# A change to a kernel

A Trainium2 kernel in raw Bass. Each change is traced through the code before it is run; then its result is given, and at the end why.

## The inputs

From the reference program:

~~~python
D_MODEL = 1024
BATCH = 1
SEQ = 512
DEPTH = 1
GRID_W = 64
CTX_LEN = 256
N_HEADS = 8
QK_NOPE_DIM = 64
QK_ROPE_DIM = 32
V_HEAD_DIM = 64
Q_LORA_RANK = 384
KV_LORA_RANK = 256
ROPE_THETA = 10000.0
CONV_DIM = 512
CONV_WIDTH = 3
D_FF = 2816
Q_BLOCK = 128
EPS = 1e-6
ATTN_DIM = N_HEADS * V_HEAD_DIM
KV_END = KV_LORA_RANK
KR_END = KV_END + QK_ROPE_DIM
Q_END = KR_END + Q_LORA_RANK
CX_END = Q_END + CONV_DIM
CB_END = CX_END + CONV_DIM
CC_END = CB_END + CONV_DIM
GA_END = CC_END + D_MODEL
GC_END = GA_END + D_MODEL
IN_COLS = GC_END
kernel_name = 'hybrid_mla_shortconv_convffn_dit_block'
_drawn_inputs = setup_inputs
def setup_inputs(seed: int = 0) -> dict:
    key = jax.random.key(seed)
    ks = jax.random.split(key, 24)
    L, D = DEPTH, D_MODEL
    def nrm(k, shape, fan_in, gain=1.0):
        return jax.random.normal(k, shape, jnp.float32) * (gain * fan_in ** -0.5)
    def norm_gain(k, shape):
        return 1.0 + 0.05 * jax.random.normal(k, shape, jnp.float32)
    def bias(k, shape):
        return 0.02 * jax.random.normal(k, shape, jnp.float32)
    return {
        'x': jax.random.normal(ks[0], (BATCH, SEQ, D), jnp.float32),
        'c': jax.random.normal(ks[1], (BATCH, D), jnp.float32),
        'ctx': jax.random.normal(ks[2], (BATCH, CTX_LEN, D), jnp.float32),
        'c_ctx': jax.random.normal(ks[3], (D,), jnp.float32),
        'w_ada': nrm(ks[4], (L, D, 6 * D), D, 0.5),
        'b_ada': bias(ks[5], (L, 6 * D)),
        'norm1_g': norm_gain(ks[6], (L, D)),
        'w_in': nrm(ks[7], (L, D, IN_COLS), D),
        'q_norm_g': norm_gain(ks[8], (L, Q_LORA_RANK)),
        'kv_norm_g': norm_gain(ks[9], (L, KV_LORA_RANK)),
        'w_uq': nrm(ks[10], (L, Q_LORA_RANK, N_HEADS * (QK_NOPE_DIM + QK_ROPE_DIM)), Q_LORA_RANK),
        'w_ukv': nrm(ks[11], (L, KV_LORA_RANK, N_HEADS * (QK_NOPE_DIM + V_HEAD_DIM)), KV_LORA_RANK),
        'conv_w': nrm(ks[12], (L, CONV_WIDTH, CONV_DIM), CONV_WIDTH),
        'conv_b': bias(ks[13], (L, CONV_DIM)),
        'w_attn_out': nrm(ks[14], (L, ATTN_DIM, D), ATTN_DIM),
        'w_conv_out': nrm(ks[15], (L, CONV_DIM, D), CONV_DIM),
        'w_o': nrm(ks[16], (L, D, D), D),
        'norm2_g': norm_gain(ks[17], (L, D)),
        'w_up': nrm(ks[18], (L, D, 2 * D_FF), D),
        'ffn_conv_w': nrm(ks[19], (L, CONV_WIDTH, 2 * D_FF), CONV_WIDTH),
        'ffn_conv_b': bias(ks[20], (L, 2 * D_FF)),
        'w_down': nrm(ks[21], (L, D_FF, D), D_FF),
        'final_g': norm_gain(ks[22], (D,)),
    }
def setup_inputs(seed=0):
    import zlib
    import numpy as np
    out = dict(_drawn_inputs(seed))
    spreads = {}
    factors = {'ctx': 8.0,
     'c_ctx': 4.159,
     'norm1_g': 3.045,
     'q_norm_g': 8.0,
     'kv_norm_g': 8.0,
     'w_uq': 4.16,
     'conv_b': 26.147,
     'norm2_g': 3.579,
     'ffn_conv_b': 8.0}
    for name, (base, spread) in spreads.items():
        noise = np.random.default_rng([zlib.crc32(name.encode()), seed]).standard_normal(out[name].shape)
        drawn = base * np.exp(spread * noise) if base else spread * noise
        out[name] = __import__('jax').numpy.asarray(drawn.astype(out[name].dtype))
    for name, factor in factors.items():
        out[name] = (out[name] * factor).astype(out[name].dtype)
    return out
~~~

## The kernel

This version passes the check below. Parts that the changes do not touch are left out, as marked.

~~~python
from contextlib import ExitStack
import numpy as np
import concourse.bass as bass
from concourse import mybir
F32 = mybir.dt.float32
F32R = mybir.dt.float32r
ACT = mybir.ActivationFunctionType
ALU = mybir.AluOpType
AX = mybir.AxisListType
P = 128
D = 1024
T = 512
C = 256
K = T + C
GRID_W = 64
HEADS = 8
NOPE, ROPE, VDIM = 64, 32, 64
QK = NOPE + ROPE
QR, KVR = 384, 256
CONV = 512
FF = 2816
EPS = 1e-6
THETA = 10000.0
KV_END = KVR
KR_END = KV_END + ROPE
Q_END = KR_END + QR
CX_END = Q_END + CONV
CB_END = CX_END + CONV
CC_END = CB_END + CONV
GA_END = CC_END + D
DT = D // P
QT, KVT, CT, FT = QR // P, KVR // P, CONV // P, FF // P
TT, CTT, KT = T // P, C // P, K // P
SCALE = float(QK) ** -0.5
SLOTS = 4
UNIT = 1024
BANK = 512
R_C, R_CC, R_BADA, R_N1, R_N2, R_FG = 0, 8, 16, 64, 72, 80
R_QG = 88
R_KVG = R_QG + QT
R_CB = R_KVG + KVT
R_CW = R_CB + CT
R_END0 = R_CW + 3 * CT
R_FW = P
R_FB = R_FW + 6 * FT
R_END = R_FB + 2 * FT
U_ADA = 0
U_Q = U_ADA + 2 * DT
U_KV = U_Q + QT
U_KR = U_KV + KVT
U_UQ = U_KR + 1
U_V = U_UQ + HEADS // 2
U_N = U_V + 1
U_CONV = U_N + 1
U_MERGE = U_CONV + 3 * CT
U_O = U_MERGE + 3 * DT
U_UP = U_O + DT
U_DOWN = U_UP + 2 * FT
U_ALL = U_DOWN + FT
CONV_SPLITS = (8, 14, 20, 26)
def build(nc, x, c, ctx, c_ctx, w_ada, b_ada, norm1_g, w_in, q_norm_g, kv_norm_g, w_uq, w_ukv, conv_w,
          conv_b, w_attn_out, w_conv_out, w_o, norm2_g, w_up, ffn_conv_w, ffn_conv_b, w_down, final_g,
          rope_tab, out):
    stack = ExitStack()
    with stack:
        def sem(name):
            return stack.enter_context(nc.semaphore(name))
        def sb(name, shape, dt=F32, scope=stack):
            return scope.enter_context(nc.sbuf_tensor(name, shape, dt))
# ... lines 70 to 74 left out
        work = sb("work", [P, 6, T])
        tab = sb("tab", [P, T])
        ident = sb("ident", [P, P])
        ones = sb("ones", [P, P])
# ... lines 79 to 84 left out
        small = sb("small", [P, 32])
# ... lines 86 to 96 left out
        qhi = sb("qhi", [P, HEADS, T], F32R, scope=att)
        qlo = sb("qlo", [P, HEADS, T], F32R, scope=att)
# ... lines 99 to 104 left out
        pthi = sb("pthi", [P, KT, T], F32R, scope=att)
        ptlo = sb("ptlo", [P, KT, T], F32R, scope=att)
        ckhi = sb("ckhi", [P, KVT, K], F32R, scope=att)
        cklo = sb("cklo", [P, KVT, K], F32R, scope=att)
        khi = sb("khi", [P, 2, K], F32R, scope=att)
        klo = sb("klo", [P, 2, K], F32R, scope=att)
        vs = sb("vs", [P, KT, HEADS, 2 * VDIM], F32R, scope=att)
# ... lines 112 to 114 left out
        prob = sb("prob", [P, 2, K], scope=att)
# ... lines 116 to 142 left out
        ps = stack.enter_context(nc.psum_tensor("ps", [P, 8, BANK], F32))
        def wide(bank):
            return ps[:, bank:bank + 2, :].rearrange("p b n -> p (b n)")[:, 0:K]
        raw_loaded = [sem(f"raw_loaded{s}") for s in range(SLOTS)]
        w_hi, w_lo, w_used = sem("w_hi"), sem("w_lo"), sem("w_used")
        S = {}
        def s(name):
            if name not in S:
                S[name] = sem(name)
            return S[name]
        def wait(e, semaphore, value):
            if not (isinstance(value, int) and value <= 0):
                e.wait_ge(semaphore, value)
        def col(t, at):
            return t[:, bass.ds(at, 1)] if not isinstance(at, int) else t[:, at:at + 1]
        def at1(t, i):
            if isinstance(i, int):
                return t[:, i, :]
            return t[:, bass.ds(i, 1), :].rearrange("p a n -> p (a n)")
        def rows_of(w, k0, k1, c0, n):
            cols = w[:, c0:c0 + n] if isinstance(c0, int) else w[:, bass.ds(c0, n)]
            return cols.rearrange("(k p) n -> p k n", p=P)[:, k0:k1, :]
        def load(sp, u, slot, pieces):
            wait(sp, w_lo, u - SLOTS + 1)
            if not isinstance(u, int):
                sp.sem_inc(s("load_turn"), 1)
            for dst, src in pieces:
                sp.dma_start(dst, src).then_inc(raw_loaded[slot], 16)
        def column_tile(slot, w, c0, kt=DT):
            view = raw[:, slot, 0:kt * P].rearrange("p (k n) -> p k n", n=P)
            h = kt // 2
            return [(view[:, 0:h, :], rows_of(w, 0, h, c0, P)), (view[:, h:kt, :], rows_of(w, h, kt, c0, P))]
        def merge_tile(slot, d):
            view = raw[:, slot, :].rearrange("p (k n) -> p k n", n=P)
            return [(view[:, 0:CT, :], rows_of(w_attn_out, 0, CT, d * P, P)),
                    (view[:, CT:2 * CT, :], rows_of(w_conv_out, 0, CT, d * P, P))]
        def down_tile(slot, k):
            r = w_down[k * P:(k + 1) * P, :] if isinstance(k, int) else w_down[bass.ds(k * P, P), :]
            return [(raw[:, slot, 0:512], r[:, 0:512]), (raw[:, slot, 512:1024], r[:, 512:1024])]
        def arrived(e, u, slot):
            e.wait_ge(raw_loaded[slot], 32 * ((u - slot) // SLOTS + 1) if isinstance(u, int) else (u - slot) * 8 + 32)
        def plain(t, slot, n=UNIT):
            return [t[:, slot, 0:n]]
        def headed_raw(slot, g):
            v = raw[:, slot, 0:g * QK].rearrange("p (g n) -> p g n", n=QK)
            r = v[:, :, NOPE:QK].rearrange("p g (a h j) -> p g a h j", a=2, h=2)
            return [v, r[:, :, :, 1, :], r[:, :, :, 0, :]]
        def headed(t, slot, g):
            v = t[:, slot, 0:g * P].rearrange("p (g n) -> p g n", n=P)
            r = v[:, :, QK:P].rearrange("p g (a h j) -> p g a h j", a=2, h=2)
            return [v[:, :, 0:QK], r[:, :, :, 0, :], r[:, :, :, 1, :]]
        def views(u, slot):
            if isinstance(u, int) and u == U_KR:
                return headed_raw(slot, DT), headed(whi, slot, DT), headed(wlo, slot, DT)
            if isinstance(u, int) and U_UQ <= u < U_UQ + 4:
                return headed_raw(slot, 2 * QT), headed(whi, slot, 2 * QT), headed(wlo, slot, 2 * QT)
            return plain(raw, slot), plain(whi, slot), plain(wlo, slot)
        def split_hi(act, u, slot):
            arrived(act, u, slot)
            wait(act, w_used, u - SLOTS + 1)
            rv, hv, _ = views(u, slot)
            for n, (r, h) in enumerate(zip(rv, hv)):
                ins = nc.scalar.activation(h, r, ACT.Copy)
            ins.then_inc(w_hi, 1)
        def split_lo(e, u, slot, engine=None):
            e.wait_ge(w_hi, u + 1)
            rv, hv, lv = views(u, slot)
            for r, h, l in zip(rv, hv, lv):
                ins = (engine or nc.gpsimd).tensor_tensor(out=l, in0=r, in1=h.bitcast(F32), op=ALU.subtract)
            ins.then_inc(w_lo, 1)
        def used(e, u):
            e.wait_ge(w_used, u + 1)
        def query_ready(e, h):
            if h % 2 == 0:
                e.wait_ge(s("q_ps"), h // 2 + 1)
            else:
                used(e, U_UQ + h // 2)
        def keys_ready(e, pair, part):
            if (pair, part) == (HEADS // 2 - 1, 1):
                used(e, U_N)
            else:
                e.wait_ge(s("k_ps"), 2 * pair + part + 1)
        flat = work[:].rearrange("p a n -> p (a n)")
        sqk = [flat[:, m * K:(m + 1) * K] for m in range(2)]
        def qval(h):
            return (work[:, 3, :], qtmp[:])[h % 2]
        def probs(g):
            if g % 4 < 2:
                return prob[:, g % 4, :]
            return flat[:, 2 * T + (g % 4 - 2) * K:2 * T + (g % 4 - 1) * K]
        def neg_max(g):
            return small[:, 14 + g % 4:15 + g % 4]
        def exp_sum(g):
            return small[:, 18 + g % 4:19 + g % 4]
        def inv_sum(g):
            return small[:, 22 + g % 4:23 + g % 4]
        G = flat[:, 0:3 * P].rearrange("p (g n) -> p g n", n=P)
        def tile_of(t, slot, k, n=P):
            return t[:, slot, k * n:(k + 1) * n]
        def mm3(pe, o, l, r, start, stop):
            pe.matmul(o, l[0], r[0], start=start, stop=False)
            pe.matmul(o, l[0], r[1], start=False, stop=False)
            return pe.matmul(o, l[1], r[0], start=False, stop=stop)
        def project(pe, o, slot, hi, lo, kt=DT, k0=0, start=True, stop=True):
            for k in range(kt):
                last = mm3(pe, o, (tile_of(whi, slot, k0 + k), tile_of(wlo, slot, k0 + k)),
                           (hi[:, k, :], lo[:, k, :]), start and k == 0, stop and k == kt - 1)
            return last
# ... lines 251 to 259 left out
        def _(sp):
# ... lines 261 to 283 left out
            def load_ada2(n, k, g):
                wait(sp, s("ada2_used"), n - 1)
                if not isinstance(n, int):
                    sp.sem_inc(s("load_turn"), 1)
                rows = w_ada[k * P:(k + 1) * P, :] if isinstance(k, int) else w_ada[bass.ds(k * P, P), :]
                sp.dma_start(ada2[:, g % 2, :], rows[:, (2 + g) * D:(3 + g) * D]).then_inc(s(f"ada2_loaded{g % 2}"), 16)
            for j in range(CT):
                for n, end in enumerate((Q_END, CB_END, CX_END)):
                    u = U_CONV + 3 * j + n
                    load(sp, u, u % SLOTS, column_tile(u % SLOTS, w_in, end + j * P))
                    if (j, n) in ((2, 1), (3, 1)):
                        if j == 2:
                            sp.wait_ge(s("pv_ps"), HEADS)
                        for m in range(2):
                            load_ada2(2 * (j - 2) + m, 0, 2 * (j - 2) + m)
            def merge_loads(i):
                for n in range(12):
                    dd, what = n // 3, n % 3
                    d = 4 * i + dd
                    u = U_MERGE + 12 * i + n
                    slot = n % SLOTS
                    load(sp, u, slot, merge_tile(slot, d) if what == 2 else
                         column_tile(slot, w_in, (CC_END, GA_END)[what] + d * P))
                    load_ada2(4 + 12 * i + n, 1 + 3 * i + n // 4, n % 4)
# ... lines 308 to 332 left out
        def _(pool):
            nc.gpsimd.memset(ident[:], 0.0).then_inc(s("consts"), 1)
            nc.gpsimd.memset(ones[:], 1.0).then_inc(s("consts"), 1)
            nc.gpsimd.memset(eps[:], EPS).then_inc(s("consts"), 1)
            pool.wait_ge(s("consts"), 3)
            nc.gpsimd.affine_select(out=ident[:], in_=ident[:], compare_op=ALU.not_equal, fill=1.0, base=0,
                                    pattern=[[-1, P]], channel_multiplier=1).then_inc(s("consts"), 1)
            nc.gpsimd.memset(chl[:].bitcast(F32), 0.0).then_inc(s("chl_zero"), 1)
            pool.wait_ge(s("mods1"), 8)
            for n in range(2 * DT):
                k, (lo, hi, g, m) = n % DT, ((0, T, 0, mod), (T, K, 1, modc))[n // DT]
                wait(pool, s("h_lo"), n - 1)
                nc.gpsimd.tensor_scalar(ht[:, n % 2, lo:hi], xnT[:, k, lo:hi], gain[:, g, k:k + 1],
                                        m[:, k:k + 1], ALU.mult, ALU.add).then_inc(s("h_t"), 1)
                if n == 4:
                    pool.wait_ge(w_lo, U_Q)
                if n in (4, 8, 11, 14):
                    split_lo(pool, U_Q + (4, 8, 11, 14).index(n), (U_Q + (4, 8, 11, 14).index(n)) % SLOTS)
            for u in range(U_Q + 4, U_CONV):
                split_lo(pool, u, u % SLOTS)
            for g in range(HEADS * TT):
                pool.wait_ge(s("rsum"), g + 1)
                nc.gpsimd.tensor_scalar(probs(g), probs(g), inv_sum(g), None, ALU.mult).then_inc(s("p_norm"), 1)
                if g - 1 in CONV_SPLITS:
                    n = CONV_SPLITS.index(g - 1)
                    split_lo(pool, U_CONV + n, n)
            for u in range(U_CONV + 4, U_MERGE):
                split_lo(pool, u, u % SLOTS)
            with pool.Fori(0, (U_DOWN - U_MERGE) // 4) as i:
                for n in range(4):
                    split_lo(pool, U_MERGE + 4 * i + n, n)
            with pool.Fori(0, FT // 4) as i:
# ... lines 365 to 369 left out
        def _(act):
            def rows_to(g, r0, a, n):
                act.dma_start(G[r0:r0 + n, g, :], a).then_inc(s("prm_loaded" if g == 0 else "prm_ffn_loaded"), 16)
            rows_to(0, R_C, c.rearrange("a (r n) -> (a r) n", n=P), 8)
            rows_to(0, R_CC, c_ctx.rearrange("(r n) -> r n", n=P), 8)
# ... lines 375 to 398 left out
            def xT_copy(t):
                act.wait_ge(s("xT_ps"), t + 1)
                nc.scalar.activation(xnT[:, 4:8, t * P:(t + 1) * P], ps[:, 5 + 2 * (t % 2), :]
                                     .rearrange("p (k n) -> p k n", n=P), ACT.Copy).then_inc(s("xT_act"), 1)
# ... lines 403 to 434 left out
            for m in range(KVT):
# ... lines 436 to 439 left out
                if m == 0:
                    for mm in range(QT):
                        act.wait_ge(s("cq_t"), mm + 1)
                        nc.scalar.activation(cqhi[:, mm, :], cqraw[:, mm, :], ACT.Copy).then_inc(s("cq_hi"), 1)
            split_hi(act, U_UQ + 3, (U_UQ + 3) % SLOTS)
            act.wait_ge(s("kstat_ps"), 1)
            nc.scalar.activation(sqk[1], wide(2), ACT.Sqrt, bias=eps[:, 0:1], scale=1.0 / KVR).then_inc(s("k_rms"), 1)
            for h in range(HEADS):
                query_ready(act, h)
                wait(act, s("q_lo"), h - 1)
                nc.scalar.activation(qval(h)[0:NOPE, :], ps[0:NOPE, 4 + h % 4, :], ACT.Copy, scale=SCALE).then_inc(s("q_nope"), 1)
                act.wait_ge(s("q_rope"), 3 * h + 3)
                act.wait_ge(s("q_nope"), h + 1)
                nc.scalar.activation(qhi[0:QK, h, :], qval(h)[0:QK, :], ACT.Copy).then_inc(s("q_hi"), 1)
                if h in (1, 3):
                    split_hi(act, U_V + h // 2, (U_V + h // 2) % SLOTS)
                if h == 3:
                    for m in range(KVT):
                        act.wait_ge(s("ck_t"), m + 1)
                        nc.scalar.activation(ckhi[:, m, :], ckraw[:, m, :], ACT.Copy).then_inc(s("ck_hi"), 1)
            for kt in range(KT):
                if kt < KT - 1:
                    act.wait_ge(s("v_ps"), kt + 1)
                else:
                    used(act, U_V)
                nc.scalar.activation(vs[:, kt, :, 0:VDIM], ps[:, kt % 4, :].rearrange("p (h n) -> p h n", n=VDIM),
                                     ACT.Copy).then_inc(s("v_hi"), 1)
            def keys_hi(pair, part):
                lo, hi = ((0, T), (T, K))[part]
                keys_ready(act, pair, part)
                wait(act, s("s_ps"), 8 * pair)
                for b in range(2):
                    nc.scalar.activation(khi[0:NOPE, b, lo:hi], ps[b * NOPE:(b + 1) * NOPE, 6, 0:hi - lo],
                                         ACT.Copy).then_inc(s("k_hi"), 1)
            keys_hi(0, 0)
            keys_hi(0, 1)
            def exps(g):
                act.wait_ge(s("nmax"), g + 1)
                wait(act, s("t_ps"), g - 3)
                nc.scalar.activation(probs(g), wide(2 * (g % 2)), ACT.Exp, bias=neg_max(g), scale=1.0,
                                     accum_out=exp_sum(g)).then_inc(s("p_exp"), 1)
            def output_hi(h):
                r = slice((h % 2) * VDIM, (h % 2 + 1) * VDIM)
                act.wait_ge(s("pv_ps"), h + 1)
                wait(act, s("o_sum"), h)
                nc.scalar.activation(work[r, 0, :], ps[VDIM:P, 7, :], ACT.Copy).then_inc(s("o_part"), 1)
                act.wait_ge(s("o_sum"), h + 1)
                nc.scalar.activation(qhi[r, h // 2 * 2, :], work[r, 1, :], ACT.Copy).then_inc(s("o_hi"), 1)
            exps(0)
            exps(1)
            for g in range(HEADS * TT):
                h, t = g // TT, g % TT
                if g + 2 < HEADS * TT:
                    exps(g + 2)
                new_keys = h % 2 == 1 and t == 1 and h < HEADS - 1
                if new_keys:
                    keys_hi((h + 1) // 2, 0)
                if t == 0 and h >= 1:
                    output_hi(h - 1)
                act.wait_ge(s("t_ps"), g + 1)
                nc.scalar.activation(pthi[:, :, t * P:(t + 1) * P], wide(4).rearrange("p (k n) -> p k n", n=P),
                                     ACT.Copy).then_inc(s("pt_hi"), 1)
                if new_keys:
                    keys_hi((h + 1) // 2, 1)
                if g in CONV_SPLITS:
                    n = CONV_SPLITS.index(g)
                    split_hi(act, U_CONV + n, n)
            output_hi(HEADS - 1)
            for j in range(CT):
                cx, y = work[:, 3 * (j % 2), :], work[:, 3 * (j % 2) + 2, :]
                used(act, U_CONV + 3 * j)
                wait(act, s("z_lo"), j - 1)
                if j == 0:
                    act.wait_ge(s("o_lo"), HEADS)
                nc.scalar.activation(cx, ps[:, 3 * (j % 2), :], ACT.Copy).then_inc(s("c_x"), 1)
                split_hi(act, U_CONV + 3 * j + 4, (3 * j + 4) % SLOTS)
                act.wait_ge(s("c_prod"), j + 1)
# ... lines 517 to 519 left out
                act.wait_ge(s("c_z"), j + 1)
                nc.scalar.activation(zhi[:, j, :], work[:, 3 * (j % 2), :], ACT.Copy).then_inc(s("z_hi"), 1)
                split_hi(act, U_CONV + 3 * j + 6, (3 * j + 6) % SLOTS)
            def merge_hi(i, first):
# ... lines 524 to 600 left out
        def _(dve):
# ... lines 602 to 605 left out
            def xT_copy(t):
                dve.wait_ge(s("xT_ps"), t + 1)
                nc.vector.tensor_copy(xnT[:, 0:4, t * P:(t + 1) * P], ps[:, 4 + 2 * (t % 2), :]
                                      .rearrange("p (k n) -> p k n", n=P)).then_inc(s("xT_dve"), 1)
# ... lines 610 to 673 left out
            def value_lo(kt):
                dve.wait_ge(s("v_hi"), kt + 1)
                nc.vector.tensor_tensor(out=vs[:, kt, :, VDIM:], in0=ps[:, kt % 4, :].rearrange("p (h n) -> p h n", n=VDIM),
                                        in1=vs[:, kt, :, 0:VDIM].bitcast(F32), op=ALU.subtract).then_inc(s("v_lo"), 1)
            for h in range(HEADS):
# ... lines 679 to 681 left out
                for n, (r, at) in enumerate(((r1, NOPE), (r2, QK))):
                    nc.vector.scalar_tensor_tensor(out=r, in0=ps[at:at + ROPE, 4 + h % 4, :], scalar=SCALE, in1=tab[at:at + ROPE, :],
                                                   op0=ALU.mult, op1=ALU.mult).then_inc(s("q_rope"), 1)
                dve.wait_ge(s("q_rope"), 3 * h + 2)
                wait(dve, s("q_lo"), h - 1)
                nc.vector.tensor_tensor(out=qval(h)[NOPE:QK, :], in0=r1, in1=r2, op=ALU.add).then_inc(s("q_rope"), 1)
                dve.wait_ge(s("q_hi"), h + 1)
                nc.vector.tensor_tensor(out=qlo[0:QK, h, :], in0=qval(h)[0:QK, :], in1=qhi[0:QK, h, :].bitcast(F32),
                                        op=ALU.subtract).then_inc(s("q_lo"), 1)
                if h == 1:
                    dve.wait_ge(s("k_rms"), 1)
                    nc.vector.reciprocal(sqk[0], sqk[1]).then_inc(s("k_rinv"), 1)
                    dve.wait_ge(s("k_rinv"), 1)
                    for m in range(KVT):
                        nc.vector.scalar_tensor_tensor(out=ckraw[:, m, :], in0=ckraw[:, m, :], scalar=prm[:, R_KVG + m:R_KVG + m + 1],
                                                       in1=sqk[0], op0=ALU.mult, op1=ALU.mult).then_inc(s("ck_t"), 1)
                if h == 4:
                    for m in range(KVT):
                        dve.wait_ge(s("ck_hi"), m + 1)
                        nc.vector.tensor_tensor(out=cklo[:, m, :], in0=ckraw[:, m, :], in1=ckhi[:, m, :].bitcast(F32),
                                                op=ALU.subtract).then_inc(s("ck_lo"), 1)
            for kt in range(KT):
                value_lo(kt)
            def keys_lo(pair, part):
                lo, hi = ((0, T), (T, K))[part]
                for b in range(2):
                    dve.wait_ge(s("k_hi"), 4 * pair + 2 * part + b + 1)
                    nc.vector.tensor_tensor(out=klo[0:NOPE, b, lo:hi], in0=ps[b * NOPE:(b + 1) * NOPE, 6, 0:hi - lo],
                                            in1=khi[0:NOPE, b, lo:hi].bitcast(F32), op=ALU.subtract).then_inc(s("k_lo"), 1)
            keys_lo(0, 0)
            keys_lo(0, 1)
            def maxima(g):
                dve.wait_ge(s("s_ps"), g + 1)
                wait(dve, s("p_exp"), g - 3)
                nc.vector.reduce_max(neg_max(g), wide(2 * (g % 2)), AX.X, negate=True).then_inc(s("nmax"), 1)
            def inverse(g):
                dve.wait_ge(s("p_exp"), g + 1)
                wait(dve, s("p_norm"), g - 3)
                nc.vector.reciprocal(inv_sum(g), exp_sum(g)).then_inc(s("rsum"), 1)
            def output_sum(h):
                r = slice((h % 2) * VDIM, (h % 2 + 1) * VDIM)
                dve.wait_ge(s("o_part"), h + 1)
                wait(dve, s("o_lo"), h)
                nc.vector.tensor_tensor(out=work[r, 1, :], in0=ps[0:VDIM, 7, :], in1=work[r, 0, :], op=ALU.add).then_inc(s("o_sum"), 1)
            def output_lo(h):
                r = slice((h % 2) * VDIM, (h % 2 + 1) * VDIM)
                dve.wait_ge(s("o_hi"), h + 1)
                nc.vector.tensor_tensor(out=qlo[r, h // 2 * 2, :], in0=work[r, 1, :], in1=qhi[r, h // 2 * 2, :].bitcast(F32),
                                        op=ALU.subtract).then_inc(s("o_lo"), 1)
            maxima(0)
            maxima(1)
            inverse(0)
            inverse(1)
            for g in range(HEADS * TT):
                h, t = g // TT, g % TT
                if g + 2 < HEADS * TT:
                    maxima(g + 2)
                new_keys = h % 2 == 1 and t == 1 and h < HEADS - 1
                if new_keys:
                    keys_lo((h + 1) // 2, 0)
                if t == 0 and h >= 1:
                    output_sum(h - 1)
                    output_lo(h - 1)
                dve.wait_ge(s("pt_hi"), g + 1)
                nc.vector.tensor_tensor(out=ptlo[:, :, t * P:(t + 1) * P], in0=wide(4).rearrange("p (k n) -> p k n", n=P),
                                        in1=pthi[:, :, t * P:(t + 1) * P].bitcast(F32), op=ALU.subtract).then_inc(s("pt_lo"), 1)
                if new_keys:
                    keys_lo((h + 1) // 2, 1)
                if g + 2 < HEADS * TT:
                    inverse(g + 2)
            output_sum(HEADS - 1)
            output_lo(HEADS - 1)
            def ada2_add(n, k, g):
                gg = g * D
                if isinstance(n, int):
                    dve.wait_ge(s(f"ada2_loaded{g % 2}"), 16 * (n // 2 + 1))
                else:
                    dve.wait_ge(s(f"ada2_loaded{g % 2}"), (n - g % 2) * 8 + 16)
                cv = cvec[:, k, 0:1] if isinstance(k, int) else cvec[:, bass.ds(k, 1), 0:1].rearrange("p a b -> p (a b)")
                if isinstance(k, int) and k == 0:
                    nc.vector.tensor_scalar(adacc[:, gg:gg + D], ada2[:, g % 2, :], cv, None, ALU.mult).then_inc(s("ada2_used"), 1)
                else:
                    dve.wait_ge(s("ada2_used"), n - 3)
                    nc.vector.scalar_tensor_tensor(out=adacc[:, gg:gg + D], in0=ada2[:, g % 2, :], scalar=cv,
                                                   in1=adacc[:, gg:gg + D], op0=ALU.mult, op1=ALU.add).then_inc(s("ada2_used"), 1)
            for j in range(CT):
                b = 3 * (j % 2)
                cx, prod, y = (work[:, b + n, :] for n in range(3))
                used(dve, U_CONV + 3 * j + 1)
                dve.wait_ge(s("c_x"), j + 1)
                nc.vector.tensor_tensor(out=prod, in0=ps[:, b + 1, :], in1=cx, op=ALU.mult).then_inc(s("c_prod"), 1)
                dve.wait_ge(s("c_mid"), j + 1)
                nc.vector.scalar_tensor_tensor(out=y[:, 1:T], in0=prod[:, 0:T - 1], scalar=prm[:, R_CW + j:R_CW + j + 1],
                                               in1=y[:, 1:T], op0=ALU.mult, op1=ALU.add).then_inc(s("c_tap"), 1)
                dve.wait_ge(s("c_tap"), 2 * j + 1)
                nc.vector.scalar_tensor_tensor(out=y[:, 0:T - 1], in0=prod[:, 1:T], scalar=prm[:, R_CW + 2 * CT + j:R_CW + 2 * CT + j + 1],
# ... lines 778 to 831 left out
            def h2_t(k):
                wait(dve, s("h2_lo"), k - 1)
                nc.vector.scalar_tensor_tensor(out=work[:, k % 2, :], in0=x2T[:, k, :], scalar=gain[:, 2, k:k + 1],
                                               in1=work[:, 4, :], op0=ALU.mult, op1=ALU.mult).then_inc(s("h2_t"), 1)
# ... lines 836 to 881 left out
        def _(pe):
# ... lines 883 to 886 left out
            def unit(u):
                pe.wait_ge(w_lo, u + 1)
# ... lines 889 to 926 left out
            for n, u in enumerate((U_KV, U_KV + 1, U_KR)):
# ... lines 928 to 931 left out
                if n == 1:
                    pe.wait_ge(s("prm_ffn"), 1)
                    pe.wait_ge(s("q_sum"), QT - 1)
                    pe.matmul(ps[:, 3, :], ones[:], work[:, 3, :], start=True, stop=True).then_inc(s("qstat_ps"), 1)
                if n == 2:
                    pe.wait_ge(s("p_raw"), QT)
# ... lines 938 to 941 left out
            pe.matmul(ps[:, 3, 0:C], ones[:], sqk[0][:, T:K], start=True, stop=True)
            pe.matmul(ps[:, 2, :], ones[:], sqk[0][:, 0:T], start=True, stop=True).then_inc(s("kstat_ps"), 1)
            pe.wait_ge(s("cq_lo"), QT)
            pe.wait_ge(s("p_raw"), QT + KVT)
            for h in range(HEADS):
# ... lines 947 to 950 left out
                for k in range(QT):
                    w = tuple(t[:, slot, (2 * k + h % 2) * P:(2 * k + h % 2 + 1) * P] for t in (whi, wlo))
                    last = mm3(pe, ps[:, 4 + h % 4, :], w, (cqhi[:, k, :], cqlo[:, k, :]), k == 0, k == QT - 1)
                last.then_inc(s("q_ps") if h % 2 == 0 else w_used, 1)
            def keys(pair, part):
                lo, hi = ((0, T), (T, K))[part]
                slot = U_N % SLOTS
                wait(pe, s("k_lo"), 4 * pair + 2 * part)
                for k in range(KVT):
                    w = tuple(t[:, slot, k * 512 + pair * P:k * 512 + (pair + 1) * P] for t in (whi, wlo))
                    last = mm3(pe, ps[:, 6, 0:hi - lo], w, (ckhi[:, k, lo:hi], cklo[:, k, lo:hi]), k == 0, k == KVT - 1)
                last.then_inc(w_used if (pair, part) == (HEADS // 2 - 1, 1) else s("k_ps"), 1)
            unit(U_V)
            pe.wait_ge(s("ck_lo"), KVT)
# ... lines 965 to 967 left out
            for kt in range(KT):
                wait(pe, s("v_lo"), kt - 3)
                for k in range(KVT):
                    last = mm3(pe, ps[:, kt % 4, :], (ckhi[:, k, kt * P:(kt + 1) * P], cklo[:, k, kt * P:(kt + 1) * P]),
                               (tile_of(whi, slot, k, 512), tile_of(wlo, slot, k, 512)), k == 0, k == KVT - 1)
                last.then_inc(s("v_ps") if kt < KT - 1 else w_used, 1)
            unit(U_N)
            pe.wait_ge(s("q_lo"), HEADS - 1)
            keys(0, 0)
            keys(0, 1)
            def scores(g):
                h, t = g // TT, g % TT
                wait(pe, s("p_exp"), g - 1)
                if g == 0:
                    pe.wait_ge(s("q_lo"), HEADS)
                    pe.wait_ge(s("v_lo"), KT)
                pe.wait_ge(s("k_lo"), 4 * (h // 2) + 4)
                q = tuple(x_[0:QK, h, t * P:(t + 1) * P] for x_ in (qhi, qlo))
                for bank, lo, hi in ((1, T, K), (0, 0, T)):
                    last = mm3(pe, ps[:, 2 * (g % 2) + bank, 0:hi - lo], q,
                               (khi[0:QK, h % 2, lo:hi], klo[0:QK, h % 2, lo:hi]), True, True)
                last.then_inc(s("s_ps"), 1)
            def transposes(g):
                pe.wait_ge(s("p_norm"), g + 1)
                wait(pe, s("pt_lo"), g)
                for kt in range(KT):
                    last = pe.transpose(wide(4)[:, kt * P:(kt + 1) * P], probs(g)[:, kt * P:(kt + 1) * P], ident[:])
                last.then_inc(s("t_ps"), 1)
            def output(h):
                pe.wait_ge(s("pt_lo"), TT * (h + 1))
                wait(pe, s("o_sum"), h)
                for kt in range(KT):
                    for n, p_ in enumerate((pthi, ptlo)):
                        last = pe.matmul(ps[:, 7, :], vs[:, kt, h, :], p_[:, kt, :], start=kt == 0 and n == 0,
                                         stop=kt == KT - 1 and n == 1)
                last.then_inc(s("pv_ps"), 1)
            scores(0)
            scores(1)
            for g in range(HEADS * TT):
                h, t = g // TT, g % TT
                pair_end = h % 2 == 1 and h < HEADS - 1
                if g + 2 < HEADS * TT and not (pair_end and t == 2):
                    scores(g + 2)
                if pair_end and t == 1:
                    keys((h + 1) // 2, 0)
                transposes(g)
                if pair_end and t == 1:
                    keys((h + 1) // 2, 1)
                if pair_end and t == 2:
                    scores(g + 2)
                if t == 0 and h >= 1:
                    output(h - 1)
            output(HEADS - 1)
            for j in range(CT):
                for n in range(3):
                    u = U_CONV + 3 * j + n
                    unit(u)
                    wait(pe, s("c_z"), j - 1)
                    project(pe, ps[:, 3 * (j % 2) + n, :], u % SLOTS, hhi, hlo).then_inc(w_used, 1)
            def merge(i, first):
                for dd in range(4):
                    d, b = 4 * i + dd, 4 * (dd % 2)
                    if first and dd == 0:
                        pe.wait_ge(s("z_lo"), CT)
                        pe.wait_ge(s("o_lo"), HEADS)
                    if not (first and dd < 2):
                        pe.wait_ge(s("m_prod"), 2 * d - 2)
                    for n in range(2):
                        m = 3 * dd + n
                        pe.wait_ge(w_lo, U_MERGE + 12 * i + m + 1)
                        project(pe, ps[:, b + n, :], m % SLOTS, hhi, hlo).then_inc(w_used, 1)
                    m = 3 * dd + 2
                    slot = m % SLOTS
                    pe.wait_ge(w_lo, U_MERGE + 12 * i + m + 1)
                    for k in range(CT):
                        mm3(pe, ps[:, b + 2, :], (tile_of(whi, slot, k), tile_of(wlo, slot, k)),
# ... lines 1044 to 1048 left out
            def mod_rows(b0):
                for b in range(b0, b0 + 4):
                    pe.matmul(ps[0:1, 4 + b % 4, :], ones[:, 0:1], adacc[:, b * 512:(b + 1) * 512], start=True, stop=True).then_inc(s("rows2_ps"), 1)
            pe.wait_ge(s("m_lo"), DT)
            def residual_in(d):
                wait(pe, s("x2_in"), d - 3)
                for t in range(TT):
                    last = pe.transpose(ps[:, 4 + d % 4, t * P:(t + 1) * P], xtok[:, t, d * P:(d + 1) * P], ident[:])
                last.then_inc(s("xT2_ps"), 1)
# ... lines 1058 to 1119 left out
            def result(d):
                pe.wait_ge(s("y_t"), d + 1)
                for t in range(TT):
                    last = pe.transpose(ps[:, d, t * P:(t + 1) * P], yT[:, d, t * P:(t + 1) * P], ident[:])
                last.then_inc(s("y_ps"), 1)
# ... lines 1125 to 1139 left out
_SHARED = ["x", "c", "ctx", "c_ctx", "w_ada", "b_ada", "norm1_g", "w_in", "q_norm_g", "kv_norm_g", "w_uq", "w_ukv",
# ... lines 1141 to 1147 left out
    for a, at in enumerate((t // GRID_W, t % GRID_W)):
# ... lines 1149 to 1153 left out
def kernel(**inputs):
# ... lines 1155 to 1164 left out
    for name, a in arrays.items():
        args.append(nc.dram_tensor(name, a.shape, mybir.dt.from_np(a.dtype), kind="ExternalInput").ap())
    args.append(nc.dram_tensor("out_dram", (T, D), F32, kind="ExternalOutput").ap())
# ... lines 1168 to 1171 left out
~~~

## The check

Each version is built for the chip and then run in the instruction-level simulator with its race detector on. The run must end, and the outputs must be finite and agree with the reference within bounds. A version can fail by a data race, a semaphore race, a deadlock, NaN or inf, wrong values, a read of memory that it has not written, or a refusal by the build. The simulator fills memory that was never written with NaN and refuses most reads of bytes that still belong to an earlier tile.

## Change 1, to the kernel above

~~~diff
--- before.py
+++ after.py
@@ -57,7 +57,7 @@
 U_UP = U_O + DT
 U_DOWN = U_UP + 2 * FT
 U_ALL = U_DOWN + FT
-CONV_SPLITS = (8, 14, 20, 26)
+CONV_SPLITS = (9, 13, 17, 21)
 def build(nc, x, c, ctx, c_ctx, w_ada, b_ada, norm1_g, w_in, q_norm_g, kv_norm_g, w_uq, w_ukv, conv_w,
           conv_b, w_attn_out, w_conv_out, w_o, norm2_g, w_up, ffn_conv_w, ffn_conv_b, w_down, final_g,
           rope_tab, out):
@@ -227,15 +227,16 @@
         def qval(h):
             return (work[:, 3, :], qtmp[:])[h % 2]
         def probs(g):
-            if g % 4 < 2:
-                return prob[:, g % 4, :]
-            return flat[:, 2 * T + (g % 4 - 2) * K:2 * T + (g % 4 - 1) * K]
+            if g % 3 < 2:
+                return prob[:, g % 3, :]
+            return flat[:, 2 * T:2 * T + K]
+        kraw = flat[:, 2 * T + K:2 * T + 2 * K]
         def neg_max(g):
             return small[:, 14 + g % 4:15 + g % 4]
-        def exp_sum(g):
-            return small[:, 18 + g % 4:19 + g % 4]
-        def inv_sum(g):
-            return small[:, 22 + g % 4:23 + g % 4]
+        def exp_sum(g, n=1):
+            return small[:, 18 + g % 8:18 + g % 8 + n]
+        inv_sum = small[:, 8:8 + TT]
+        diag = work[:, 5, :]
         G = flat[:, 0:3 * P].rearrange("p (g n) -> p g n", n=P)
         def tile_of(t, slot, k, n=P):
             return t[:, slot, k * n:(k + 1) * n]
@@ -293,7 +294,7 @@
                     load(sp, u, u % SLOTS, column_tile(u % SLOTS, w_in, end + j * P))
                     if (j, n) in ((2, 1), (3, 1)):
                         if j == 2:
-                            sp.wait_ge(s("pv_ps"), HEADS)
+                            sp.wait_ge(s("pv_ps"), 2 * HEADS)
                         for m in range(2):
                             load_ada2(2 * (j - 2) + m, 0, 2 * (j - 2) + m)
             def merge_loads(i):
@@ -350,12 +351,48 @@
                     split_lo(pool, U_Q + (4, 8, 11, 14).index(n), (U_Q + (4, 8, 11, 14).index(n)) % SLOTS)
             for u in range(U_Q + 4, U_CONV):
                 split_lo(pool, u, u % SLOTS)
-            for g in range(HEADS * TT):
-                pool.wait_ge(s("rsum"), g + 1)
-                nc.gpsimd.tensor_scalar(probs(g), probs(g), inv_sum(g), None, ALU.mult).then_inc(s("p_norm"), 1)
-                if g - 1 in CONV_SPLITS:
-                    n = CONV_SPLITS.index(g - 1)
-                    split_lo(pool, U_CONV + n, n)
+            def keys_split(h):
+                pool.wait_ge(s("k_raw"), h // 2 * 2 + 2)
+                wait(pool, s("s_ps"), TT * (h - 1))
+                src = kraw[h % 2 * NOPE:(h % 2 + 1) * NOPE, :]
+                nc.gpsimd.tensor_copy(khi[0:NOPE, h % 2, :], src).then_inc(s("k_hi"), 1)
+                if h % 2 == 0:
+                    pool.wait_ge(s("k_hi"), h + 1)
+                    nc.gpsimd.tensor_tensor(out=klo[0:NOPE, 0, :], in0=src, in1=khi[0:NOPE, 0, :].bitcast(F32),
+                                            op=ALU.subtract).then_inc(s("k_lo_even"), 1)
+            def diagonals(h):
+                pool.wait_ge(s("rsum"), h + 1)
+                wait(pool, s("r_ps"), h)
+                for t in range(TT):
+                    nc.gpsimd.tensor_scalar(diag[:, t * P:(t + 1) * P], ident[:], inv_sum[:, t:t + 1], None, ALU.mult).then_inc(s("diag"), 1)
+            def output_lo(h):
+                r = slice((h % 2) * VDIM, (h % 2 + 1) * VDIM)
+                pool.wait_ge(s("o_hi"), h + 1)
+                nc.gpsimd.tensor_tensor(out=qlo[r, h // 2 * 2, :], in0=work[r, 1, :], in1=qhi[r, h // 2 * 2, :].bitcast(F32),
+                                        op=ALU.subtract).then_inc(s("o_lo"), 1)
+            keys_split(0)
+            pool.wait_ge(s("k_lo_even"), 1)
+            keys_split(1)
+            pool.wait_ge(s("k_hi"), 2)
+            for h in range(HEADS):
+                if h >= 1:
+                    pool.wait_ge(s("diag"), TT * h)
+                if 1 <= h < HEADS - 1:
+                    keys_split(h + 1)
+                    if h % 2 == 0:
+                        pool.wait_ge(s("k_hi"), h + 2)
+                    else:
+                        pool.wait_ge(s("k_lo_even"), h // 2 + 2)
+                if h >= 1:
+                    output_lo(h - 1)
+                    pool.wait_ge(s("o_lo"), h)
+                if 3 <= h < 7:
+                    split_lo(pool, U_CONV + h - 3, h - 3)
+                    pool.wait_ge(w_lo, U_CONV + h - 2)
+                diagonals(h)
+            pool.wait_ge(s("diag"), TT * HEADS)
+            output_lo(HEADS - 1)
+            pool.wait_ge(s("o_lo"), HEADS)
             for u in range(U_CONV + 4, U_MERGE):
                 split_lo(pool, u, u % SLOTS)
             with pool.Fori(0, (U_DOWN - U_MERGE) // 4) as i:
@@ -464,46 +501,51 @@
                     used(act, U_V)
                 nc.scalar.activation(vs[:, kt, :, 0:VDIM], ps[:, kt % 4, :].rearrange("p (h n) -> p h n", n=VDIM),
                                      ACT.Copy).then_inc(s("v_hi"), 1)
-            def keys_hi(pair, part):
+            def keys_raw(pair, part):
                 lo, hi = ((0, T), (T, K))[part]
                 keys_ready(act, pair, part)
-                wait(act, s("s_ps"), 8 * pair)
-                for b in range(2):
-                    nc.scalar.activation(khi[0:NOPE, b, lo:hi], ps[b * NOPE:(b + 1) * NOPE, 6, 0:hi - lo],
-                                         ACT.Copy).then_inc(s("k_hi"), 1)
-            keys_hi(0, 0)
-            keys_hi(0, 1)
+                wait(act, s("k_lo_even"), pair)
+                wait(act, s("k_lo_odd"), pair)
+                nc.scalar.activation(kraw[:, lo:hi], ps[:, 6, 0:hi - lo], ACT.Copy).then_inc(s("k_raw"), 1)
+            keys_raw(0, 0)
+            keys_raw(0, 1)
             def exps(g):
                 act.wait_ge(s("nmax"), g + 1)
-                wait(act, s("t_ps"), g - 3)
+                wait(act, s("t_ps"), g - 2)
                 nc.scalar.activation(probs(g), wide(2 * (g % 2)), ACT.Exp, bias=neg_max(g), scale=1.0,
                                      accum_out=exp_sum(g)).then_inc(s("p_exp"), 1)
+            def output_part(h):
+                r = slice((h % 2) * VDIM, (h % 2 + 1) * VDIM)
+                act.wait_ge(s("pv_ps"), 2 * h + 2)
+                wait(act, s("o_sum"), h)
+                nc.scalar.activation(work[r, 0, :], ps[VDIM:P, 7, :], ACT.Copy).then_inc(s("o_part"), 1)
             def output_hi(h):
                 r = slice((h % 2) * VDIM, (h % 2 + 1) * VDIM)
-                act.wait_ge(s("pv_ps"), h + 1)
-                wait(act, s("o_sum"), h)
-                nc.scalar.activation(work[r, 0, :], ps[VDIM:P, 7, :], ACT.Copy).then_inc(s("o_part"), 1)
-                act.wait_ge(s("o_sum"), h + 1)
+                act.wait_ge(s("o_val"), h + 1)
                 nc.scalar.activation(qhi[r, h // 2 * 2, :], work[r, 1, :], ACT.Copy).then_inc(s("o_hi"), 1)
             exps(0)
             exps(1)
             for g in range(HEADS * TT):
                 h, t = g // TT, g % TT
+                act.wait_ge(s("t_ps0"), g + 1)
+                wait(act, s("pv_ps"), g // 2 - 1)
+                nc.scalar.activation(pthi[:, 0:4, t * P:(t + 1) * P], ps[:, 4, :].rearrange("p (k n) -> p k n", n=P),
+                                     ACT.Copy).then_inc(s("pt_hi"), 1)
+                act.wait_ge(s("t_ps"), g + 1)
+                nc.scalar.activation(pthi[:, 4:KT, t * P:(t + 1) * P], ps[:, 5, 0:K - 4 * P].rearrange("p (k n) -> p k n", n=P),
+                                     ACT.Copy).then_inc(s("pt_hi"), 1)
                 if g + 2 < HEADS * TT:
                     exps(g + 2)
-                new_keys = h % 2 == 1 and t == 1 and h < HEADS - 1
-                if new_keys:
-                    keys_hi((h + 1) // 2, 0)
                 if t == 0 and h >= 1:
+                    output_part(h - 1)
+                if t == 2 and h >= 1:
                     output_hi(h - 1)
-                act.wait_ge(s("t_ps"), g + 1)
-                nc.scalar.activation(pthi[:, :, t * P:(t + 1) * P], wide(4).rearrange("p (k n) -> p k n", n=P),
-                                     ACT.Copy).then_inc(s("pt_hi"), 1)
-                if new_keys:
-                    keys_hi((h + 1) // 2, 1)
+                if t >= 2 and h % 2 == 0 and h + 2 < HEADS:
+                    keys_raw(h // 2 + 1, t - 2)
                 if g in CONV_SPLITS:
                     n = CONV_SPLITS.index(g)
                     split_hi(act, U_CONV + n, n)
+            output_part(HEADS - 1)
             output_hi(HEADS - 1)
             for j in range(CT):
                 cx, y = work[:, 3 * (j % 2), :], work[:, 3 * (j % 2) + 2, :]
@@ -702,55 +744,47 @@
                                                 op=ALU.subtract).then_inc(s("ck_lo"), 1)
             for kt in range(KT):
                 value_lo(kt)
-            def keys_lo(pair, part):
-                lo, hi = ((0, T), (T, K))[part]
-                for b in range(2):
-                    dve.wait_ge(s("k_hi"), 4 * pair + 2 * part + b + 1)
-                    nc.vector.tensor_tensor(out=klo[0:NOPE, b, lo:hi], in0=ps[b * NOPE:(b + 1) * NOPE, 6, 0:hi - lo],
-                                            in1=khi[0:NOPE, b, lo:hi].bitcast(F32), op=ALU.subtract).then_inc(s("k_lo"), 1)
-            keys_lo(0, 0)
-            keys_lo(0, 1)
             def maxima(g):
                 dve.wait_ge(s("s_ps"), g + 1)
                 wait(dve, s("p_exp"), g - 3)
                 nc.vector.reduce_max(neg_max(g), wide(2 * (g % 2)), AX.X, negate=True).then_inc(s("nmax"), 1)
-            def inverse(g):
-                dve.wait_ge(s("p_exp"), g + 1)
-                wait(dve, s("p_norm"), g - 3)
-                nc.vector.reciprocal(inv_sum(g), exp_sum(g)).then_inc(s("rsum"), 1)
-            def output_sum(h):
+            def inverse(h):
+                dve.wait_ge(s("p_exp"), TT * (h + 1))
+                wait(dve, s("diag"), TT * h)
+                nc.vector.reciprocal(inv_sum, exp_sum(TT * h, TT)).then_inc(s("rsum"), 1)
+            def output_value(h):
                 r = slice((h % 2) * VDIM, (h % 2 + 1) * VDIM)
                 dve.wait_ge(s("o_part"), h + 1)
                 wait(dve, s("o_lo"), h)
                 nc.vector.tensor_tensor(out=work[r, 1, :], in0=ps[0:VDIM, 7, :], in1=work[r, 0, :], op=ALU.add).then_inc(s("o_sum"), 1)
-            def output_lo(h):
-                r = slice((h % 2) * VDIM, (h % 2 + 1) * VDIM)
-                dve.wait_ge(s("o_hi"), h + 1)
-                nc.vector.tensor_tensor(out=qlo[r, h // 2 * 2, :], in0=work[r, 1, :], in1=qhi[r, h // 2 * 2, :].bitcast(F32),
-                                        op=ALU.subtract).then_inc(s("o_lo"), 1)
+                dve.wait_ge(s("o_sum"), h + 1)
+                dve.wait_ge(s("r_ps"), h + 1)
+                nc.vector.tensor_tensor(out=work[r, 1, :], in0=ps[r, 6, :], in1=work[r, 1, :], op=ALU.mult).then_inc(s("o_val"), 1)
+            def keys_lo(h):
+                dve.wait_ge(s("k_hi"), h + 1)
+                nc.vector.tensor_tensor(out=klo[0:NOPE, 1, :], in0=kraw[NOPE:P, :], in1=khi[0:NOPE, 1, :].bitcast(F32),
+                                        op=ALU.subtract).then_inc(s("k_lo_odd"), 1)
             maxima(0)
+            keys_lo(1)
             maxima(1)
-            inverse(0)
-            inverse(1)
             for g in range(HEADS * TT):
                 h, t = g // TT, g % TT
                 if g + 2 < HEADS * TT:
                     maxima(g + 2)
-                new_keys = h % 2 == 1 and t == 1 and h < HEADS - 1
-                if new_keys:
-                    keys_lo((h + 1) // 2, 0)
-                if t == 0 and h >= 1:
-                    output_sum(h - 1)
-                    output_lo(h - 1)
-                dve.wait_ge(s("pt_hi"), g + 1)
-                nc.vector.tensor_tensor(out=ptlo[:, :, t * P:(t + 1) * P], in0=wide(4).rearrange("p (k n) -> p k n", n=P),
-                                        in1=pthi[:, :, t * P:(t + 1) * P].bitcast(F32), op=ALU.subtract).then_inc(s("pt_lo"), 1)
-                if new_keys:
-                    keys_lo((h + 1) // 2, 1)
-                if g + 2 < HEADS * TT:
-                    inverse(g + 2)
-            output_sum(HEADS - 1)
-            output_lo(HEADS - 1)
+                if t == 0 and h >= 2 and h % 2 == 0:
+                    keys_lo(h + 1)
+                if t == 2:
+                    inverse(h)
+                dve.wait_ge(s("pt_hi"), 2 * g + 1)
+                nc.vector.tensor_tensor(out=ptlo[:, 0:4, t * P:(t + 1) * P], in0=ps[:, 4, :].rearrange("p (k n) -> p k n", n=P),
+                                        in1=pthi[:, 0:4, t * P:(t + 1) * P].bitcast(F32), op=ALU.subtract).then_inc(s("pt_lo0"), 1)
+                dve.wait_ge(s("pt_hi"), 2 * g + 2)
+                nc.vector.tensor_tensor(out=ptlo[:, 4:KT, t * P:(t + 1) * P],
+                                        in0=ps[:, 5, 0:K - 4 * P].rearrange("p (k n) -> p k n", n=P),
+                                        in1=pthi[:, 4:KT, t * P:(t + 1) * P].bitcast(F32), op=ALU.subtract).then_inc(s("pt_lo"), 1)
+                if t == 1 and h >= 1:
+                    output_value(h - 1)
+            output_value(HEADS - 1)
             def ada2_add(n, k, g):
                 gg = g * D
                 if isinstance(n, int):
@@ -955,7 +989,8 @@
             def keys(pair, part):
                 lo, hi = ((0, T), (T, K))[part]
                 slot = U_N % SLOTS
-                wait(pe, s("k_lo"), 4 * pair + 2 * part)
+                wait(pe, s("k_raw"), 2 * pair + part)
+                wait(pe, s("o_val"), 2 * pair - 2)
                 for k in range(KVT):
                     w = tuple(t[:, slot, k * 512 + pair * P:k * 512 + (pair + 1) * P] for t in (whi, wlo))
                     last = mm3(pe, ps[:, 6, 0:hi - lo], w, (ckhi[:, k, lo:hi], cklo[:, k, lo:hi]), k == 0, k == KVT - 1)
@@ -981,43 +1016,48 @@
                 if g == 0:
                     pe.wait_ge(s("q_lo"), HEADS)
                     pe.wait_ge(s("v_lo"), KT)
-                pe.wait_ge(s("k_lo"), 4 * (h // 2) + 4)
+                pe.wait_ge(s(("k_lo_even", "k_lo_odd")[h % 2]), h // 2 + 1)
                 q = tuple(x_[0:QK, h, t * P:(t + 1) * P] for x_ in (qhi, qlo))
                 for bank, lo, hi in ((1, T, K), (0, 0, T)):
                     last = mm3(pe, ps[:, 2 * (g % 2) + bank, 0:hi - lo], q,
                                (khi[0:QK, h % 2, lo:hi], klo[0:QK, h % 2, lo:hi]), True, True)
                 last.then_inc(s("s_ps"), 1)
             def transposes(g):
-                pe.wait_ge(s("p_norm"), g + 1)
-                wait(pe, s("pt_lo"), g)
-                for kt in range(KT):
-                    last = pe.transpose(wide(4)[:, kt * P:(kt + 1) * P], probs(g)[:, kt * P:(kt + 1) * P], ident[:])
-                last.then_inc(s("t_ps"), 1)
-            def output(h):
-                pe.wait_ge(s("pt_lo"), TT * (h + 1))
-                wait(pe, s("o_sum"), h)
+                pe.wait_ge(s("p_exp"), g + 1)
+                for half, lo, hi in ((0, 0, 4), (1, 4, KT)):
+                    wait(pe, s("pt_lo" if half else "pt_lo0"), g)
+                    for kt in range(lo, hi):
+                        last = pe.transpose(ps[:, 4 + half, (kt - lo) * P:(kt - lo + 1) * P], probs(g)[:, kt * P:(kt + 1) * P], ident[:])
+                    last.then_inc(s("t_ps" if half else "t_ps0"), 1)
+            def output(h, half):
+                pe.wait_ge(s("pt_lo"), TT * h + 2 * half + 2)
+                wait(pe, s("o_val"), h)
+                q = slice(half * 2 * P, (half + 1) * 2 * P)
                 for kt in range(KT):
                     for n, p_ in enumerate((pthi, ptlo)):
-                        last = pe.matmul(ps[:, 7, :], vs[:, kt, h, :], p_[:, kt, :], start=kt == 0 and n == 0,
+                        last = pe.matmul(ps[:, 7, q], vs[:, kt, h, :], p_[:, kt, q], start=kt == 0 and n == 0,
                                          stop=kt == KT - 1 and n == 1)
                 last.then_inc(s("pv_ps"), 1)
+            def row_factors(h):
+                pe.wait_ge(s("k_raw"), min(2 * (h // 2) + 4, HEADS))
+                pe.wait_ge(s("diag"), TT * (h + 1))
+                pe.matmul(ps[:, 6, :], ones[:], diag, start=True, stop=True).then_inc(s("r_ps"), 1)
             scores(0)
             scores(1)
             for g in range(HEADS * TT):
                 h, t = g // TT, g % TT
-                pair_end = h % 2 == 1 and h < HEADS - 1
-                if g + 2 < HEADS * TT and not (pair_end and t == 2):
+                if g + 2 < HEADS * TT:
                     scores(g + 2)
-                if pair_end and t == 1:
-                    keys((h + 1) // 2, 0)
                 transposes(g)
-                if pair_end and t == 1:
-                    keys((h + 1) // 2, 1)
-                if pair_end and t == 2:
-                    scores(g + 2)
                 if t == 0 and h >= 1:
-                    output(h - 1)
-            output(HEADS - 1)
+                    output(h - 1, 1)
+                    row_factors(h - 1)
+                if t == 2:
+                    output(h, 0)
+                if t >= 2 and h % 2 == 0 and h + 2 < HEADS:
+                    keys(h // 2 + 1, t - 2)
+            output(HEADS - 1, 1)
+            row_factors(HEADS - 1)
             for j in range(CT):
                 for n in range(3):
                     u = U_CONV + 3 * j + n
~~~

### Trace

1. Diff in order.
- `CONV_SPLITS` becomes 9, 13, 17, 21.
- `probs` has three slots: two in `prob`, one in flat 1024:1792. `kraw` is flat 1792:2560 and `diag` is row 5, 2560:3072.
- `exp_sum` has eight columns, 18..25. `inv_sum` is columns 8..11.
- SP waits for `pv_ps` 16.
- Pool takes the key splits, the diagonals and `output_lo`.
- ACT gets `keys_raw`, split `pthi` copies and `output_part`.
- DVE gets a per-head `inverse`, `output_value`, and `keys_lo` for odd heads.
- PE gets half-head outputs, `row_factors` into bank 6, and earlier `keys`.

2. Do the `work` regions collide? K=768, so 1024+768=1792, +768=2560, +512=3072. They are disjoint, and rows 0 and 1 stay with the output values.

3. Is `kraw` written while row 3 or the rope temporaries are live? Row 3 holds `qval(6)`. `keys(0,0)` follows `q_lo` 7, and ACT follows `k_ps` 1. The definition of `r1, r2` is left out. Even if they lie in rows 4 and 5, ACT passed `q_rope` 24 for head 7, after their last read, before `keys_raw`. Ordered.

4. Start-up. `k_raw` reaches 2, then Pool's `keys_split(0)` gives `k_hi` 1 and `k_lo_even` 1, and `keys_split(1)` gives `k_hi` 2. PE's `scores(0)` needs `k_lo_even` 1, so `maxima(0)` proceeds. `keys_lo(1)` gives `k_lo_odd` 1, needed by `scores(4)`. No cycle.

5. Later keys. Pool iteration 1 runs `keys_split(2)`: `k_raw` 4, `s_ps` 4, so head 0 is finished with slot 0. Iteration 2 runs `keys_split(3)` after `s_ps` 8. `scores(8)` at PE g=6 needs `k_lo_even` 2. `scores(12)` at g=10 needs `k_lo_odd` 2, which DVE makes at g=8. The last is `keys_split(7)` in iteration 6, needing `k_raw` 8 and `s_ps` 24. `keys_raw(pair, ·)` waits for both lo counts at `pair`, and each implies its hi copy. So `kraw` is not overwritten early.

6. Bank 6, shared by keys and row factors. `keys(1,0)` waits for `k_raw` 2; `keys(2,0)` for `o_val` 2; `keys(3,0)` for `o_val` 4. `row_factors(0)` and `(1)` wait for `k_raw` 4, 2 and 3 for 6, 4 to 7 for 8. Is `row_factors(1)` ordered after the read of factor 0? `output(1,0)`, earlier on PE, already waited for `o_val` 1. No overlap remains between PE, ACT and DVE there.

7. Possible cycle at a head change. PE g=4 runs `output(0,1)`, then waits for `diag` 4. Pool's `diagonals(0)` needs `rsum` 1, issued by DVE at g=2 after `p_exp` 4. ACT issues `exps(3)` at g=1. DVE at g=5 then gets `r_ps` 1 and `o_part` 1; ACT at g=6 gets `o_val` 1; Pool gets `o_hi` 1 and goes on to `diagonals(1)`. Head 3: `diagonals(3)` follows `split_lo` of U_CONV, whose high part was made at g=9. At the end, `diag` 32 precedes `r_ps` 8, `o_val` 8, `o_hi` 8 and `o_lo` 8. It drains.

8. Conversion and reuse of `pthi`. At g=4 ACT needs `pv_ps` 1, at g=6 `pv_ps` 2: exactly the halves that read those columns. `transposes(g)` waits for `pt_lo0` and `pt_lo` at g, and both follow the ACT reads of banks 4 and 5. `exps(g)` waits for `t_ps` g-2, right for three slots.

9. Does the second `start=True` in bank 7 damage the first half? The Trainium skill's PSUM page says `first_mm` clears bits over the bank, not data. The first half's group is complete before `output(h,1)` begins, so its columns keep their sums. `output(h,0)` overwrites only after `o_val` h.

10. Numerics. `diag[p, t*128+p]` holds the reciprocal, and the `ones` product puts it in every row at its token. `output_value` multiplies after the sum, waiting for `o_sum` h+1 and `r_ps` h+1. `exp_sum` columns 18..21 and 22..25 alternate by head. `exps(8)` follows `maxima(8)` at DVE g=6, behind `inverse(0)`. `inv_sum` reuse waits for `diag` 4h, `diag` reuse for `r_ps` h. Other users of `small` columns 8..11 may be left out.

11. The earlier weight splits. U_CONV+3 shares slot 3 with U_N. `split_hi` at g=21 waits for `w_used` U_CONV, given by `keys(3,1)` at PE g=19. `split_lo` for it is in Pool iteration 6. Ordered.

12. Operand rules. Pool touches only SBUF, `kraw`, `khi`, `ident`, `work` and `qhi` among it. Its subtractions have equal start partitions, and the cross-core instructions are separated by waits on `k_hi`, `k_lo_even`, `o_lo` and `diag`. On DVE, `keys_lo` has `in0=kraw[NOPE:P, :]` starting at 64 and `in1=khi[0:NOPE, 1, :]` at 0, both SBUF. Can this hang? The Trainium skill's VectorE page describes a hang when an exposed later instruction reads the same quadrant through the second interface. After each `keys_lo`, any `maxima` reads PSUM only. The next SBUF reader is the `ptlo` subtraction with `pthi` at quadrant 0, while the last first-input quadrant was 2, so it is held until the earlier one ends. No hang. The same page says the vendor's back end refuses such a `tensor_tensor`. The printed lines do not show whether this build runs that check, so this doubt stays open.

13. Tail. PE's conv projections follow `pt_lo` 32, so banks 0 to 5 are free. ACT waits for `o_lo` 8 before rewriting row 0. SP's count of 16 equals two increments times eight heads.

14. Weighing: no race, cycle or wrong slot was found. The riskiest synchronised access is the sharing of bank 6 and `kraw`, closed by `wait(pe, s("o_val"), 2 * pair - 2)`, the waits on `k_raw` and the other waits traced in steps 5 and 6. The remaining danger is a build refusal of the mixed-partition subtraction in `keys_lo`. A pass is the likelier forecast, with H as the alternative.

Verdict before the run: it passes the check (chance of passing: 68 in 100).

### Result

The version passed the check.

## Why change 1 passed

A near version failed with a data race:

~~~text
RaceCondition: Serialization hazard (Pool instruction with Q7 core 4 reading SBUF partitions 64-79 then Pool instruction with Q7 core 0 reading SBUF partitions 64-79): the earlier instruction is Pool instruction #62 and engine Pool is only synchronized with Pool instructions through #57 when the current instruction issues; two Q7 cores both reading, or both writing, the same 16 SBUF partitions at the same time can corrupt data and hang the Pool engine (seen on trn2 hardware). Make the Pool engine wait for the earlier instruction's completion before it issues the current one.
Earlier instruction:
[cut]
~~~

From that version to this one:

~~~diff
--- before.py
+++ after.py
@@ -372,14 +372,26 @@
                                         op=ALU.subtract).then_inc(s("o_lo"), 1)
             keys_split(0)
+            pool.wait_ge(s("k_lo_even"), 1)
             keys_split(1)
+            pool.wait_ge(s("k_hi"), 2)
             for h in range(HEADS):
+                if h >= 1:
+                    pool.wait_ge(s("diag"), TT * h)
                 if 1 <= h < HEADS - 1:
                     keys_split(h + 1)
+                    if h % 2 == 0:
+                        pool.wait_ge(s("k_hi"), h + 2)
+                    else:
+                        pool.wait_ge(s("k_lo_even"), h // 2 + 2)
                 if h >= 1:
                     output_lo(h - 1)
+                    pool.wait_ge(s("o_lo"), h)
                 if 3 <= h < 7:
                     split_lo(pool, U_CONV + h - 3, h - 3)
+                    pool.wait_ge(w_lo, U_CONV + h - 2)
                 diagonals(h)
+            pool.wait_ge(s("diag"), TT * HEADS)
             output_lo(HEADS - 1)
+            pool.wait_ge(s("o_lo"), HEADS)
             for u in range(U_CONV + 4, U_MERGE):
                 split_lo(pool, u, u % SLOTS)
~~~

The weakest place is the new Pool sequence. It mixes tiles that start at partition 0 with halves that start at partition 64.

- The four `diagonals` instructions and `split_lo` cover 128 partitions, so Q7 core 4 reads 64-79.
- An odd `keys_split` reads `kraw[h % 2 * NOPE:(h % 2 + 1) * NOPE, :]`, and an odd `output_lo` reads `work[r, 1, :]`. Both start at 64, so core 0 reads 64-79.

The rule comes from the message: two Q7 cores must not both read, or both write, the same 16 partitions at once. The Trainium skill's GPSIMD page adds that consecutive Pool instructions are no barrier between cores.

`pool.wait_ge(s("diag"), TT * h)` makes Pool wait for the previous head's four diagonals before either half-height read. The waits on `k_lo_even`, `k_hi`, `o_lo` and `w_lo` separate the other groups of Pool instructions. Some of these fall at a change of start partition, such as `k_hi` 2 between `keys_split(1)` and `diagonals(0)`. Others do not, such as the `w_lo` wait, which stands between `split_lo` and `diagonals`, both of full height.

The near version had none of these added waits. Its message shows a core 4 read of 64-79 followed by a core 0 read, with Pool synchronized only through #57 while the earlier instruction was #62. The earlier one is likely a `diagonals` instruction and the later one an odd `keys_split` or `output_lo`. The message does not name them.

On a chip. No chip run of this version is shown, and a pass in the simulator leaves that open.

The trace in hindsight. The forecast was right. Step 12 decided it in part. It said "the cross-core instructions are separated by waits on" `k_hi`, `k_lo_even`, `o_lo` and `diag`, of which `o_lo` and `diag` are real closing lines. It omitted the `w_lo` wait, and never worked out which core reads partitions 64-79. Step 14 then ranked bank 6 and `kraw` as riskiest, although the near run failed on Pool.



The result settles step 12's open doubt for this check: the build accepted `keys_lo` with starts 64 and 0. Step 3 rested on unseen definitions of `r1, r2`, and step 10 on unseen users of `small`; the run found no fault in either.

To carry over. When a change gives Pool work on half-height tiles starting at partition 64 next to 128-partition instructions, map each operand's cores from its start partition. Then check that a completion wait separates any two instructions in which different cores read, or write, the same 16 partitions.
